# A change to a kernel

A Trainium2 kernel in Tile. Each change is traced through the code before it is run; then its result is given, and at the end why.

## The inputs

From the reference program:

~~~python
D_MODEL = 1024
BATCH = 1
SEQ = 2048
DEPTH = 1
D_MIX = D_MODEL
D_ATTN = D_MIX // 2
HEAD_DIM = 64
N_HEADS = D_ATTN // HEAD_DIM
N_KV_HEADS = 2
Q_PER_KV = N_HEADS // N_KV_HEADS
D_KV = N_KV_HEADS * HEAD_DIM
WINDOW = 128
BLOCK = 128
D_SSM = D_MIX - D_ATTN
SSM_GROUP = 16
N_SSM_GROUPS = D_SSM // SSM_GROUP
STATE = 64
D_IN = D_ATTN + 2 * D_KV + D_SSM
N_EXPERTS = 32
TOP_K = 4
D_FF = D_MODEL
SWIGLU_LIMIT = 7.0
SWIGLU_ALPHA = 1.702
EPS = 1e-6
NEG_INF = -1e30
kernel_name = "hybrid_swa_s5_moe_adaln_block"
~~~

The reference program's inputs, by name, type and shape:

~~~text
x: float32 [1, 2048, 1024]
c: float32 [1, 1024]
w_ada: float32 [1, 1024, 6144]
b_ada: float32 [1, 6144]
norm_mix: float32 [1, 1024]
w_in: float32 [1, 1024, 1280]
b_in: float32 [1, 1280]
q_norm: float32 [1, 64]
k_norm: float32 [1, 64]
sinks: float32 [1, 8]
lam_re: float32 [1, 32, 64]
lam_im: float32 [1, 32, 64]
log_dt: float32 [1, 32]
b_re: float32 [1, 32, 64, 16]
b_im: float32 [1, 32, 64, 16]
c_re: float32 [1, 32, 16, 64]
c_im: float32 [1, 32, 16, 64]
d_skip: float32 [1, 512]
w_glu: float32 [1, 512, 512]
b_glu: float32 [1, 512]
attn_out_norm: float32 [1, 512]
ssm_out_norm: float32 [1, 512]
w_out: float32 [1, 1024, 1024]
norm_ffn: float32 [1, 1024]
w_router: float32 [1, 1024, 32]
b_router: float32 [1, 32]
w_gate_up: float32 [1, 32, 1024, 2048]
b_gate_up: float32 [1, 32, 2048]
w_down: float32 [1, 32, 1024, 1024]
b_down: float32 [1, 32, 1024]
~~~

## The kernel

This version passes the check below. Parts that the changes do not touch are left out, as marked.

~~~python
import math
from contextlib import ExitStack
import numpy as np
import concourse.bass as bass
import concourse.tile as tile
from concourse import mybir
from concourse.bass import ds
from concourse._compat import with_exitstack
F32 = mybir.dt.float32
F16 = mybir.dt.float16
I32 = mybir.dt.int32
U32 = mybir.dt.uint32
# ... lines 13 to 16 left out
T = 2048
D = 1024
NT = T // 128
KD = D // 128
HQ, HKV, DH = 8, 2, 64
DQ, DKV, DU = 512, 128, 512
DIN = DQ + 2 * DKV + DU
# ... lines 24 to 74 left out
        if st in pos:
# ... lines 76 to 78 left out
        if st in pos:
# ... lines 80 to 129 left out
            p = ps.tile([128, 8, 128], F16, name="py")
# ... lines 131 to 236 left out
            py = pyL if last else [ps.tile([128, 512], F32, name="py" if t % 2 == 0 else ("pg", "pu")[h]) for h in range(2)]
# ... lines 238 to 336 left out
def hybrid_block_kernel(ctx: ExitStack, tc: tile.TileContext, a, out, dbg=None, stop=None):
# ... lines 338 to 340 left out
    at_d = nc.dram_tensor("attn_scratch", [T, 2 * DQ], F16, kind="Internal").ap()
# ... lines 342 to 357 left out
def mixer(mix: ExitStack, tc, ctx, a, out, u_d, at_d, h2s, tbl, bgd, id16, g2b, mask, rows, ex, dbg, stop):
# ... lines 359 to 364 left out
    def flat(t):
        n = len(t.shape)
        return t if n == 2 else t.rearrange("p a b -> p (a b)") if n == 3 else t.rearrange("p a b c -> p (a b c)")
# ... lines 368 to 378 left out
    def newton(pool, m, tag, fill=()):
        n = m.shape[1]
        v, y, t = (pool.tile([128, n], F32, name=tag + s) for s in "vyt")
        def other():
            if fill:
                fill.pop(0)()
        V.tensor_scalar(v, m, EPS, None, op0=OP.add)
        other()
        V.tensor_scalar(t.bitcast(I32), v.bitcast(I32), 1, None, op0=OP.logical_shift_right)
        V.tensor_scalar(v, v, -0.5, None, op0=OP.mult)
        V.tensor_scalar(y.bitcast(I32), t.bitcast(I32), -1.0, float(0x5F3759DF), op0=OP.mult, op1=OP.add)
        other()
        for _ in range(3):
            if n == 1:
                V.scalar_tensor_tensor(t, y, v, y, op0=OP.mult, op1=OP.mult)
            else:
                V.tensor_tensor(t, y, y, op=OP.mult)
                other()
                V.tensor_tensor(t, t, v, op=OP.mult)
            other()
            V.scalar_tensor_tensor(y, t, 1.5, y, op0=OP.add, op1=OP.mult)
            other()
        return y
# ... lines 402 to 428 left out
    gkb, gq, snk = TTf[:, 3840:3840 + DH], TTf[:, 3904:3904 + DH], TTf[:, 3968:3968 + HQ]
    aw = aph.enter_context(tc.tile_pool(name="aw", bufs=1))
    sc = aw.tile([128, D], F16, name="sc")
# ... lines 432 to 437 left out
    st = [dict() for _ in range(NT)]
    def load_x(i):
        if i < NT:
# ... lines 441 to 455 left out
    def small_loads():
# ... lines 457 to 465 left out
        for dst, src, n in ((gq, a["q_norm"], DH), (gkb, a["k_norm"], DH), (snk, a["sinks"], HQ)):
# ... lines 467 to 782 left out
    def transpose_x(i):
        st[i]["xT"] = []
        for q_, src in enumerate((xh, xl)):
# ... lines 786 to 788 left out
            d = aw.tile([128, KD, 128], F16, name=f"xT{q_}", bufs=2)
            (A.activation(flat(d), p, AF.Copy) if q_ == 0 else V.tensor_copy(flat(d), p))
# ... lines 791 to 799 left out
    m0 = aw.tile([128, 2], F32, name="m0")
# ... lines 801 to 808 left out
    for n, _ in enumerate(af):
# ... lines 810 to 817 left out
        if n == 6:
            rs0 = newton(aw, m0, "n0")
# ... lines 820 to 834 left out
    V.scalar_tensor_tensor(gkb, gkb, 1.0 / math.sqrt(DH), gq, op0=OP.mult, op1=OP.mult)
    prep.close()
    ap_ = aph.enter_context(tc.tile_pool(name="ap", bufs=1, side="right", reuse_waits="tile"))
    def new_ms():
        return aw.tile([128, 12], F32, name="ms", bufs=2)
# ... lines 840 to 849 left out
    def proj_q(i):
        p = proj(i, 0, 512)
        st[i]["qk"] = qk = ap_.tile([128, 10, DH], F32, name="qk")
        V.scalar_tensor_tensor(qk[:, 0:8].rearrange("p h d -> p (h d)"), p, 1 / SW, biasb[:, 0:512], op0=OP.mult, op1=OP.add)
    def proj_kv(i, ms):
# ... lines 855 to 857 left out
        sq = ap_.tile([128, 10, DH], F32, name="sq")
        A.activation(sq, qk, AF.Square, scale=1 / 8.0)
        vt = ap_.tile([128, DKV], F32, name="vt")
        V.scalar_tensor_tensor(vt, p[:, 128:256], 1 / SW, biasb[:, 640:768], op0=OP.mult, op1=OP.add)
        st[i]["vh"], st[i]["vl"] = ap_.tile([128, DKV], F16, name="vh", bufs=4), ap_.tile([128, DKV], F16, name="vl", bufs=4)
# ... lines 863 to 865 left out
    def proj_u(i):
        p = proj(i, 768, 1280)
        ut = ap_.tile([128, DU], F32, name="ut")
        V.scalar_tensor_tensor(ut, p, 1 / SW, biasb[:, 768:1280], op0=OP.mult, op1=OP.add)
        nc.sync.dma_start(u_d[i * 128:(i + 1) * 128, :], ut)
    def norm_qk(i, r10):
        qk = st[i]["qk"]
        V.tensor_tensor(qk, qk, r10[:, :, None].to_broadcast([128, 10, DH]), op=OP.mult)
        G.tensor_tensor(qk[:, 8:10], qk[:, 8:10], gkb[:, None, :].to_broadcast([128, 2, DH]), op=OP.mult)
        st[i]["qs"] = qs = ap_.tile([128, HQ, 2, DH], F16, name="qs")
        A.activation(qs[:, :, 0], qk[:, 0:8], AF.Copy)
        st[i]["ks"] = ks = ap_.tile([128, HKV, 2, 2, DH], F16, name="ks")
        for kv in range(HKV):
            kb = qk[:, 8 + kv, None, :].to_broadcast([128, 2, DH])
            G.tensor_copy(ks[:, kv, 0], kb)
            G.tensor_tensor(ks[:, kv, 1], kb, ks[:, kv, 0], op=OP.subtract)
    def split_q(i):
        qk, qs = st[i]["qk"], st[i]["qs"]
        V.tensor_tensor(qs[:, :, 1], qk[:, 0:8], qs[:, :, 0], op=OP.subtract)
    def transpose_qk(i, eng=None):
        qs, ks = st[i]["qs"], st[i]["ks"]
        pq = bank(F16)
        for h in range(HQ):
            PE.transpose(pq[:, h * 128:h * 128 + 128], qs[:, h].rearrange("p a d -> p (a d)"), id16)
        st[i]["qT"] = qT = ap_.tile([128, HQ, 128], F16, name="qT")
        (V.tensor_copy(flat(qT), pq) if eng else A.activation(flat(qT), pq, AF.Copy))
        pk = bank(F16)
        for kv in range(HKV):
            for q_ in range(2):
                PE.transpose(pk[:, (kv * 2 + q_) * 128:(kv * 2 + q_) * 128 + 128], ks[:, kv, q_].rearrange("p a d -> p (a d)"), id16)
        st[i]["kT"] = kT = ap_.tile([128, HKV, 2, 128], F16, name="kT", bufs=3)
        V.tensor_copy(flat(kT), pk[:, :512])
    def blocks(i):
        return (i - 1, i) if i else (i,)
    def scores(i):
        w_ = 128 * len(blocks(i))
        st[i]["S"] = S_ = ap_.tile([128, HQ, 256], F32, name="S")
        st[i]["mx"] = mx = aw.tile([128, HQ], F32, name="mx")
        mk = (mask if w_ == 256 else mask[:, 1:2]).rearrange("p b k -> p (b k)")
        st[i]["max"] = []
        for hh in range(HQ // 2):
            p = bank()
            for h2 in range(2):
                h = hh * 2 + h2
                for bi, b in enumerate(blocks(i)):
                    for q_ in range(2):
                        PE.matmul(p[:, h2 * 256 + bi * 128:h2 * 256 + bi * 128 + 128], st[i]["qT"][:, h], st[b]["kT"][:, h // 4, q_],
                                  start=q_ == 0, stop=q_ == 1)
            for h2 in range(2):
                h = hh * 2 + h2
                st[i]["max"].append(lambda h=h, p=p, o=h2 * 256: V.tensor_tensor_reduce(
                    out=S_[:, h, :w_], in0=p[:, o:o + w_], in1=mk, scale=1.0, scalar=snk[:, h:h + 1],
                    op0=OP.add, op1=OP.max, accum_out=mx[:, h:h + 1]))
    def softmax_max(i):
        nb = aw.tile([128, HQ], F32, name="nb")
        V.tensor_scalar(nb, st[i]["mx"], -1.0, LN, op0=OP.mult, op1=OP.add)
        es = aw.tile([128, HQ], F32, name="es")
        V.tensor_tensor(es, snk, nb, op=OP.add)
        st[i]["sm"] = nb, aw.tile([128, HQ], F32, name="den", bufs=2), es
    def softmax_exp(i):
        w_ = 128 * len(blocks(i))
        S_ = st[i]["S"]
        nb, den, es = st[i]["sm"]
        for h in range(HQ):
            A.activation(S_[:, h, :w_], S_[:, h, :w_], AF.Exp, bias=nb[:, h:h + 1], accum_out=den[:, h:h + 1])
        A.activation(es, es, AF.Exp)
    def softmax_hi(i):
        w_ = 128 * len(blocks(i))
        st[i]["p"] = ph, pl = ap_.tile([128, HQ, 256], F16, name="ph"), ap_.tile([128, HQ, 256], F16, name="pl")
        A.activation(ph[:, :, :w_], st[i]["S"][:, :, :w_], AF.Copy)
    def softmax_end(i):
        w_ = 128 * len(blocks(i))
        nb, den, es = st[i]["sm"]
        ph, pl = st[i]["p"]
        V.tensor_tensor(den, den, es, op=OP.add)
        V.reciprocal(den, den)
        V.tensor_tensor(pl[:, :, :w_], st[i]["S"][:, :, :w_], ph[:, :, :w_], op=OP.subtract)
        st[i]["den"] = den
    def transpose_p(i):
        st[i]["PT"] = {}
        for bi in range(len(blocks(i))):
            for q_, src in enumerate(st[i]["p"]):
                p = bank(F16)
                for h in range(HQ):
                    PE.transpose(p[:, h * 128:h * 128 + 128], src[:, h, bi * 128:bi * 128 + 128], id16)
                d = ap_.tile([128, HQ, 128], F16, name=f"PT{bi}{q_}")
                (A.activation(flat(d), p, AF.Copy) if q_ == 0 else V.tensor_copy(flat(d), p))
                st[i]["PT"][bi, q_] = d
    def pv(i):
        po = bank()
        nb_ = len(blocks(i))
        for h in range(HQ):
            n = 0
            for bi, b in enumerate(blocks(i)):
                for pq_, vq in PASS:
                    PE.matmul(po[:, h * 64:h * 64 + 64], st[i]["PT"][bi, pq_][:, h],
                              st[b]["vl" if vq else "vh"][:, (h // 4) * 64:(h // 4) * 64 + 64], start=n == 0, stop=n == nb_ * 3 - 1)
                    n += 1
        st[i]["po"] = po
    def pv_end(i, ms):
        po = st[i]["po"]
        st[i]["o"] = o = ap_.tile([128, 10, DH], F32, name="qk")[:, :HQ] if i == NT - 1 else ap_.tile([128, HQ, DH], F32, name="o")
        V.tensor_tensor(o, po.rearrange("p (h d) -> p h d", h=HQ), st[i]["den"][:, :, None].to_broadcast([128, HQ, DH]), op=OP.mult)
        A.activation(sc[:, :512], o.rearrange("p h d -> p (h d)"), AF.Square, scale=1 / math.sqrt(DQ), accum_out=ms)
        if "attn" in dbg:
# ... lines 971 to 977 stand in the diff
    def ada_second():
        def load(n):
            c, k0 = n // 4, n % 4 * 2
            w = g2b.rearrange("p (k d) -> p k d", k=2)
            nc.sync.dma_start(w, a["w_ada"][0, k0 * 128:k0 * 128 + 256, 2 * D + c * 512:2 * D + c * 512 + 512]
                              .rearrange("(k p) d -> p k d", p=128))
            return w
        w = load(0)
        yield
        for c in range(8):
            acc = ap_.tile([128, 512], F32, name="acc")
            for k in range(KD):
                if k == 0:
                    V.tensor_scalar(acc, w[:, 0], cs[:, 0:1], None, op0=OP.mult)
                else:
                    V.scalar_tensor_tensor(acc, w[:, k % 2], cs[:, k:k + 1], acc, op0=OP.mult, op1=OP.add)
                if k % 2 and 4 * c + k // 2 < 31:
                    w = load(4 * c + k // 2 + 1)
                    yield
            pend.append((c, acc))
            yield
            while pend:
                yield
            V.tensor_tensor(mod2[:, c * 4:c * 4 + 4], mcol[0][:, 0:4], cols[:, 48 + c * 4:52 + c * 4], op=OP.add)
            if c == 5:
                V.scalar_tensor_tensor(mod2[:, 16:24], mod2[:, 16:24], 1.0, cols[:, 16:24], op0=OP.add, op1=OP.mult)
            yield
    pend, mcol = [], [None]
    def mod_columns():
        if pend:
            c, acc = pend.pop()
            mcol[0] = pm = bank()
            for b in range(4):
                PE.matmul(pm[:, b:b + 1], acc[:, b * 128:(b + 1) * 128], ones32[:, 0:1], start=True, stop=True)
    NB = 4
    NS_ = 2 * NP // NB
    us = x4[:3]
    def y_load(hf):
        nc.sync.dma_start(yb[hf], u_d[hf * HALF:(hf + 1) * HALF, :].rearrange("(c t) d -> c t d", t=LC))
    def toeplitz():
        dv = x4[2][:, :512].rearrange("p (g h) -> p g h", h=GH)
        kt = Kt.rearrange("q p j h -> q (p j) h")
        G.tensor_tensor(dv, id32[:, None, 112:].to_broadcast([128, NG, GH]), Dc[:, :, None].to_broadcast([128, NG, GH]), op=OP.mult)
        G.tensor_tensor(kt, kt, dv, op=OP.add)
        shi, sh = x4[2][:, 512:864], xl.bitcast(F32)[:, :352]
        G.iota(shi.bitcast(I32), pattern=[[1, 352]], base=-112, channel_multiplier=-1)
        V.tensor_scalar(sh, shi.bitcast(I32), 0.0, None, op0=OP.is_equal)
        for t in range(LC):
            d = 7 - t
            px = bank()
            PE.matmul(px, sh[:, 112 + 16 * d:240 + 16 * d], Kt.rearrange("q p j h -> q (p j h)"), start=True, stop=True)
            dst, src = TT[:, :, :, t, :].rearrange("q p j h -> q (p j) h"), px.rearrange("q (g h) -> q g h", h=GH)
            (A.activation(dst, src, AF.Copy) if t % 2 else V.tensor_copy(dst, src))
            yield
    sb = [dict() for _ in range(NS_)]
    def s_load(n):
        hf, b = divmod(n, NP // NB)
        ur = x4[3].rearrange("p (g t h) -> p g t h", g=8, t=LC)
        A.activation(ur, yb[hf][:, :, b * 8 * GH:(b + 1) * 8 * GH].rearrange("p t (g h) -> p g t h", h=GH), AF.Copy)
    def s_turn(n):
        sb[n]["U"] = U = us[n % 4].rearrange("p (a j c) -> p a j c", a=NB, j=2)
        ur = x4[3].rearrange("p (g t h) -> p g t h", g=8, t=LC)
        for i2 in range(2):
            p = bank()
            for i in range(4):
                PE.transpose(p[:, i * 128:i * 128 + 128], ur[:, i2 * 4 + i].rearrange("p t h -> p (t h)"), id32)
            A.activation(U[:, i2 * 2:i2 * 2 + 2].rearrange("p a j c -> p (a j c)"), p, AF.Copy)
    ad = ada_second()
    for _ in range(8):
        next(tables)
    ms = new_ms()
    G.memset(ms, 1.0)
    square_x(2, ms[:, 10:11])
    have = lambda j: 0 <= j < NT
    def more():
        next(ad, None)
        next(tables, None)
    for i in range(NT):
        nms = new_ms()
        if i < 2 or i > NT - 5:
            G.memset(nms, 1.0)
        proj_q(i)
        if i and have(i + 1):
            split_x(i + 1)
        if have(i + 3):
            square_x(i + 3, nms[:, 10:11])
        if have(i - 1):
            transpose_qk(i - 1)
        mod_columns()
        if have(i - 3):
            pv(i - 3)
        if have(i - 2):
            softmax_end(i - 2)
        if have(i - 3):
            pv_end(i - 3, ms[:, 11:12])
        more()
        proj_kv(i, ms)
        if i and have(i + 1):
            transpose_x(i + 1)
        mxs = []
        if have(i - 1):
            scores(i - 1)
            mxs = st[i - 1]["max"]
            mxs.pop(0)()
        V.tensor_reduce(ms[:, 0:10], st[i]["sq"], axis=AX.X, op=OP.add)
        first = mxs[:4]
        y = newton(aw, ms, "nw", first)
        run(f() for f in first)
        if have(i + 2):
            gain_x(i + 2, y[:, 10:11])
            shift_x(i + 2, G)
        norm_qk(i, y[:, 0:10])
        if i >= 7:
            next(ad, None)
        run(f() for f in mxs[4:5])
        next(tables, None)
        split_q(i)
        run(f() for f in mxs[5:])
        if have(i - 1):
            softmax_max(i - 1)
        more()
        proj_u(i)
        if have(i - 2):
            transpose_p(i - 2)
        if have(i - 3):
            store_o(i - 3, y[:, 11:12])
        if have(i - 1):
            softmax_exp(i - 1)
        if have(i - 1):
            softmax_hi(i - 1)
        load_x(i + 4)
        if i == NT - 1:
            y_load(0)
        more()
        ms = nms
    tp_ = toeplitz()
    def shift(n):
        for _ in range(n):
            next(tp_, None)
    mod_columns()
    transpose_qk(15, V)
    pv(13)
    run(ad)
    run(tables)
# ... lines 1122 to 1153 stand in the diff
    if stop == "A":
        return
    op_ = outw.enter_context(tc.tile_pool(name="outw", bufs=1, reuse_waits="tile"))
    woh = [op_.tile([128, KD, D], F16, name=f"wo{q_}") for q_ in range(2)]
    bgl = op_.tile([128, DU], F32, name="bgl")
    sw = tabs.enter_context(tc.tile_pool(name="sw", bufs=2, side="right", reuse_waits="tile"))
    us.append(sw.tile([128, D], F32, name="u3", bufs=1))
    carry = [sw.tile([128, NP], F32, name=f"carry{q_}", bufs=1) for q_ in range(2)]
    bcast_load(bgl, a["b_glu"], DU, nc.sync)
    def mod_row(dst, i, h, new):
        dg = new()
        for b in range(4):
            V.tensor_scalar(dg[:, b * 128:b * 128 + 128], id32, mod2[:, i * 8 + h * 4 + b:i * 8 + h * 4 + b + 1], None, op0=OP.mult)
        yield
        pz = bank()
        PE.matmul(pz, ones32, dg[:, :512], start=True, stop=True)
        A.activation(dst[:, h * 512:h * 512 + 512], pz, AF.Copy)
    g1b = sw.tile([128, D], F32, name="g1b", bufs=1)
    bgu = xl.bitcast(F32).rearrange("p (e j q) -> p e j q", j=8, q=2)
    gcs = sw.tile([128, KD], F32, name="gcs", bufs=1)
    V.tensor_scalar(gcs, cols[:, 24:32], SW, None, op0=OP.mult)
    def wst():
        return sw.tile([128, D], F32, name="wst", bufs=3)
    def out_weight(k):
        w = wst()
        nc.sync.dma_start(w, a["w_out"][0, k * 128:(k + 1) * 128, :])
        yield
        G.tensor_tensor(w, w, g1b, op=OP.mult)
        yield
        A.activation(woh[0][:, k], w, AF.Copy, scale=gcs[:, k:k + 1])
        yield
        V.scalar_tensor_tensor(woh[1][:, k], w, gcs[:, k:k + 1], woh[0][:, k], op0=OP.mult, op1=OP.subtract)
    def glu_weight(k):
        w = wst()
        nc.sync.dma_start(w[:, :DU], a["w_glu"][0, k * 128:(k + 1) * 128, :])
        yield
        A.activation(wgh[0][:, k], w[:, :DU], AF.Copy, scale=SW)
        yield
        V.scalar_tensor_tensor(wgh[1][:, k], w[:, :DU], SW, wgh[0][:, k], op0=OP.mult, op1=OP.subtract)
    def expert_bias(h):
        b32 = wst()
        nc.sync.dma_start(b32[:E, :], a["b_gate_up"][0][:, h * D:(h + 1) * D])
        yield
        for q_ in range(2):
            p = bank()
            for j in range(4):
                PE.transpose(p[:, j * E:(j + 1) * E], b32[:E, j * 256 + q_:j * 256 + q_ + 255:2], id32[:E, :E])
            V.tensor_scalar(bgu[:, :, h * 4:h * 4 + 4, q_].rearrange("p e j -> p j e"), p[:, :4 * E].rearrange("p (j e) -> p j e", j=4),
                            float(q_), SW, op0=OP.add, op1=OP.mult)
    def empty_table():
        yield
        te = wst().bitcast(I32).rearrange("p (s c) -> p s c", c=2)
        G.memset(te[:, :, 0], T)
        G.memset(te[:, :, 1], 0)
        nc.sync.dma_start(tbl.rearrange("(p s) c -> p s c", p=128), te)
    def weights():
        g1, g2 = ([mod_row(d, i, h, wst) for h in range(2)] for d, i in ((g1b, 0), (g2b, 3)))
        o, gl, eb = [out_weight(k) for k in range(KD)], [glu_weight(k) for k in range(4)], [expert_bias(h) for h in range(2)]
        queue = [*g1, o[0], gl[0], o[1], gl[1], o[2], gl[2], o[3], gl[3], o[4], g2[0], o[5], g2[1], o[6], eb[0], o[7], eb[1], empty_table()]
        active = []
        while queue or active:
            for it in list(active):
                if next(it, 0) == 0:
                    active.remove(it)
            if queue:
                active.append(queue.pop(0))
                next(active[-1])
            yield
        nc.sync.dma_start(bgd.rearrange("e p c -> p e c"), bgu.rearrange("p e j q -> p e (j q)"))
    wts = weights()
    def s_in(n):
        b = n % (NP // NB)
        U = sb[n]["U"]
        pv_ = [bank(), bank()]
        for r in range(2):
            for i in range(NB):
                for j in range(2):
                    PE.matmul(pv_[r][j * 64:j * 64 + 64, i * 128:i * 128 + 128], FT[:, b * NB + i, r, j * 64:j * 64 + 64],
                              U[:, i, j], start=True, stop=True)
        sh3 = [128, NB, NC]
# ... lines 1234 to 1287 left out
    for n in range(NS_ + 2):
# ... lines 1289 to 1292 left out
        if n + 2 < NS_:
            s_load(n + 2)
# ... lines 1295 to 1311 left out
    ow = mix.enter_context(tc.tile_pool(name="ow", side="right", reuse_waits="tile", bufs=2))
# ... lines 1313 to 1333 left out
    tok = oc.tile([128, NT], I32, name="tok")
# ... lines 1335 to 1355 left out
    def transpose_hl(src, n, name, eng, bufs=2):
# ... lines 1357 to 1370 left out
    ot = [dict() for _ in range(NT)]
    def o_load(i):
        hf, t = divmod(i, LC)
        ot[i]["at"] = at = ow.tile([128, 2, DQ], F16, name="at")
# ... lines 1375 to 1399 left out
    def glu(i, ms):
# ... lines 1401 to 1411 left out
        A.activation(g2, ot[i]["z"], AF.Square, scale=1 / math.sqrt(DU), accum_out=ms)
    def split_m(i, rz):
        ot[i]["ms"] = m = ow.tile([128, 2, DU], F16, name="ms")
# ... lines 1415 to 1421 left out
    def square_r(i, ms):
        A.activation(ot[i]["x"], ot[i]["x2"], AF.Square, scale=1 / 32.0, accum_out=ms)
# ... lines 1424 to 1447 left out
    rs_ = [dict() for _ in range(NT // RB)]
# ... lines 1449 to 1538 left out
    have = lambda j: 0 <= j < NT
# ... lines 1540 to 1545 left out
    for i in range(-1, NT):
        ms = new_oms()
        if not (have(i + 1) and have(i - 1)):
            G.memset(ms, 1.0)
        ge = gelu(i + 3) if have(i + 3) else none
        gl = glu(i + 1, ms[:, 0:1]) if have(i + 1) else none
# ... lines 1552 to 1556 left out
        if have(i):
            ot[i]["po"] = [bank(), bank()]
            out_half(i, 0, ot[i]["aT"])
            ot[i]["mT"] = transpose_hl(ot[i]["ms"], 4, "mT", "va")
        if have(i - 2):
            split_h(i - 2)
        if have(i - 1):
            square_r(i - 1, ms[:, 1:2])
# ... lines 1565 to 1580 left out
        if have(i + 1) or have(i - 1):
            y = newton(ow, ms, "no", [lambda: step(sr)])
# ... lines 1583 to 1597 left out
    a_, b_ = NT - 2, NT - 1
    sr = [start_rows(i, "xo", 3) for i in range(NT - 4, NT)]
    ms = new_oms()
    V.memset(ms, 1.0)
    choose(NT // RB - 2)
    gains(NT // RB - 2, V)
    square_r(b_, ms[:, 1:2])
    y = newton(ow, ms, "no")
# ... lines 1606 to 1608 left out
    place(NT // RB - 2)
    scatter(NT - 4)
    scatter(NT - 3)
# ... lines 1612 to 1619 left out
    choose(NT // RB - 1)
    place(NT // RB - 1)
    scatter(NT - 2)
    scatter(NT - 1)
    step(ex)
    step(ex)
    gains(NT // RB - 1, V)
# ... lines 1627 to 1685 left out
~~~

## The check

Each version is built for the chip and then run in the instruction-level simulator with its race detector on. The run must end, and the outputs must be finite and agree with the reference within bounds. A version can fail by a data race, a semaphore race, a deadlock, NaN or inf, wrong values, a read of memory that it has not written, or a refusal by the build. The simulator fills memory that was never written with NaN and refuses most reads of bytes that still belong to an earlier tile. Tile gives a tile its slot at its first write; tiles of one tag take their slots in the order in which the code first writes them, while other ready work may be reordered; a deadlock over slots is found when the kernel is built.

## Change 1, to the kernel above

~~~diff
--- before.py
+++ after.py
@@ -971,7 +971,8 @@
             nc.sync.dma_start(dbg["attn"][i * 128:(i + 1) * 128, :], o.rearrange("p h d -> p (h d)"))
     def store_o(i, ro):
         of = st[i]["o"].rearrange("p h d -> p (h d)")
-        ao = ap_.tile([128, 2, DQ], F16, name="ao")
+        ao = ap_.tile([128, HQ, 2, DH], F16, name="qs") if i == NT - 1 else ap_.tile([128, 2, DQ], F16, name="ao")
+        ao = flat(ao).rearrange("p (q d) -> p q d", q=2)
         A.activation(ao[:, 0], of, AF.Copy, scale=ro)
         V.scalar_tensor_tensor(ao[:, 1], of, ro, ao[:, 0], op0=OP.mult, op1=OP.subtract)
         nc.sync.dma_start(at_d[i * 128:(i + 1) * 128, :], ao.rearrange("p q d -> p (q d)"))
@@ -1122,32 +1123,29 @@
     pv_end(13, ms[:, 11:12])
     shift(1)
     scores(15)
-    softmax_end(14)
-    y = newton(aw, ms, "nw", st[15]["max"])
     run(m() for m in st[15]["max"])
     softmax_max(15)
     y_load(1)
+    softmax_exp(15)
+    softmax_end(14)
     transpose_p(14)
-    softmax_exp(15)
     softmax_hi(15)
     shift(2)
-    store_o(13, y[:, 11:12])
-    softmax_end(15)
+    store_o(13, newton(aw, ms[:, 11:12], "ny"))
+    s_load(0)
     pv(14)
     shift(2)
-    transpose_p(15)
-    s_load(0)
     ms = new_ms()
     pv_end(14, ms[:, 0:1])
-    shift(1)
+    store_o(14, newton(aw, ms[:, 0:1], "ny"))
+    softmax_end(15)
+    transpose_p(15)
+    pv(15)
+    shift(3)
+    pv_end(15, ms[:, 1:2])
     s_turn(0)
     s_load(1)
-    pv(15)
-    shift(2)
-    pv_end(15, ms[:, 1:2])
-    y = newton(aw, ms[:, 0:2], "ny")
-    store_o(14, y[:, 0:1])
-    store_o(15, y[:, 1:2])
+    store_o(15, newton(aw, ms[:, 1:2], "ny"))
     if "u" in dbg:
         nc.sync.dma_start(dbg["u"], u_d)
     aph.close()
~~~

### Trace

1. The diff in order.
 - `store_o`: tile 15's `ao` is taken under tag "qs" with shape [128, 8, 2, 64] F16; tiles 0 to 14 keep "ao". Both are viewed as [128, 2, 512].
 - `softmax_end(14)` moves from before the max reductions of tile 15 to after `softmax_exp(15)`. The 12-column "nw" newton goes. Tags concerned: "S", "es", "den", "ph", "pl".
 - `transpose_p(14)` now follows `softmax_exp(15)` and `softmax_end(14)`.
 - `store_o(13)` uses a one-column newton, tag "ny", on `ms[:, 11:12]`. `s_load(0)` moves up.
 - `store_o(14)` moves ahead of `softmax_end(15)`, with its own "ny" newton on column 0.
 - `softmax_end(15)`, `transpose_p(15)` and `pv(15)` follow; `shift(3)` replaces later shifts; `store_o(15)` has a third "ny" newton.

2. Shape of the new `ao`. `flat` on a 4-D tile uses "p a b c -> p (a b c)": 8*2*64 = 1024 elements. "p (q d) -> p q d" with q=2 gives [128, 2, 512]. In the other branch 2*512 = 1024 comes back to the same view. The store writes `at_d[i*128:(i+1)*128, :]`, 1024 columns wide (2*DQ). Halves 0 and 1 are contiguous as before, so the DRAM layout is unchanged.

3. Is the "qs" slot free for tile 15? qs(15) is written by `norm_qk(15)` and `split_q(15)`, and read by `split_q(15)` and by `transpose_qk(15, V)`, which stands before the hunk. Nothing printed reads it after that. The slot is 8*2*64*2 = 2048 bytes per partition, what the new tile needs. No tag grows.

4. The source of `store_o(15)`: `o` is `ap_.tile([128, 10, DH], F32, name="qk")[:, :HQ]`, first written by `pv_end(15)`. qk(15) was last read by `split_q(15)` in the loop. That slot is free, and distinct from "qs".

5. Does S(15) collide with S(14)? "S" has one slot: `ap_` has bufs=1 and the tile call has no bufs. `scores(15)` itself writes only PSUM and makes lambdas. `run(m() for m in st[15]["max"])` first writes S(15). The last reader of S(14) is `softmax_end(14)`: `V.tensor_tensor(pl..., st[i]["S"]..., ph..., op=OP.subtract)`. In the old text that reader came first; now it comes after the eight reductions, `softmax_max(15)` and `softmax_exp(15)`. The reductions must therefore wait for an instruction written later, on the same engine. The bytes are safe, since S(15) gets no slot until S(14) is released. What is left is a possible deadlock.

6. Is there a cycle? The inputs of `softmax_end(14)` are den(14) and es(14) from `softmax_exp(14)`, S(14), and ph(14) from `softmax_hi(14)`; all were issued in loop trip i=15. Its output pl(14) needs pl(13) released; `transpose_p(13)` in trip 15 was the last reader, and PT(13) is consumed by `pv(13)` before the hunk, whose first statement is `pv_end(13, ...)`. Nothing it needs depends on S(15), es(15) or nb(15). The dependency graph is acyclic. VectorE's own queue is strict FIFO once emitted, so if the emitted order followed the text it would hang. The slot is assigned while ordering, however, and ready work may go ahead of an instruction that has no slot. `softmax_end(14)` is ready and can be emitted before the first reduction.

7. The same question for "es", one slot in `aw`. `softmax_max(15)` writes es(15) before `softmax_end(14)` reads es(14) in the text. The release again depends only on the ready `softmax_end(14)`, so both stalls end on one instruction. "nb": nb(14) was last read by `softmax_exp(14)`. "mx": mx(14) was last read by `softmax_max(14)`. "den" has two slots: den(15) needs den(13), last read by `pv_end(13)` at the head of the hunk.

8. Could PSUM close a cycle while the reductions stall? `scores(15)` holds four banks until they run. `softmax_end(14)` touches only SBUF, so it needs no bank. The definition of `bank` is left out, but release of S(14) cannot depend on it.

9. ph, pl and PT. `softmax_hi(15)` writes ph(15) after `transpose_p(14)` reads ph(14). `softmax_end(15)` writes pl(15) after the same transposes. `transpose_p(15)` writes PT after `pv(14)` read PT(14). All three are in text order.

10. Values under "ny". `newton` with n = 1 takes `V.scalar_tensor_tensor(t, y, v, y, mult, mult)`: y*v*y, the same product as the two-instruction form. v is [128, 1] F32, legal as a pointer scalar. Column 11 comes from `pv_end(13, ms[:, 11:12])`. In the new `ms`, which is not memset, column 0 is written by `pv_end(14)` and column 1 by `pv_end(15)`; each newton reads only its written column. No NaN byte is read.

11. Reuse of "ny". y for 14 is first written after both readers of y for 13 in `store_o(13)`; likewise y for 15. "ao" for 14 waits for the DMA of 13 through the slot. "o" for 14 is written in `pv_end(14)`, after `store_o(13)` read o(13). These follow the text, so no reordering is even needed.

12. Dropped "nw" newton: its y served only `store_o(13, y[:, 11:12])`. The eight reductions it interleaved are run by the generator that stays, so none is lost. Later printed uses of `y` assign it anew.

13. Toeplitz trips: old 1+2+2+1+2 = 8; new 1+2+2+3 = 8. `d = 7 - t` implies eight trips, so all TT columns are still written. `s_turn(0)` stays after `s_load(0)` and before `s_load(1)`, so x4[3] is read before it is overwritten. `y_load(0)` was issued in trip 15. x4[2] belongs to toeplitz; `s_turn(0)` writes x4[0].

14. PSUM in the tail: po(15) stays open across three `px` banks, where old po(14) stayed open across two `px` and four transpose banks. Fewer are open now. Each is read by VectorE or ScalarE under Tile's tracked dependencies.

15. Weighing. The one serious spot is S(15) and es(15) being written in the text before `softmax_end(14)` frees their slots. It is a text-order inversion without a cycle, and the ready `V.tensor_tensor(pl...)` that releases S(14) closes it provided it is brought forward. The remaining risk is a slot deadlock at build. The forecast is a pass, with D as the alternative.

Verdict before the run: it passes the check (chance of passing: 66 in 100).

### Result

The version deadlocked.

~~~text
DeadlockException: Deadlock detected!
Tile S_6116 (needed by I-6154, InstCustomDveAnt from kernel.py::916) is waiting for a slot of tag 'S' (without tag= or offset=, a tile's tag is its name) of pool 'ap' (bufs=1); all of that tag's slots are held by S_5866.
If the tiles on a line above must be live at the same time, raise bufs= for their tag or give some of them another tag.
  line 1680, in kernel: with _tile.TileContext(nc) as tc:
~~~

## Trying a fix

Step 5 found it: I-6154, tile 15's reduction, needs S_6116 while S_5866, tile 14's, holds the one "S" slot until `softmax_end(14)`. Step 6's rescue by reordering fails. The repair writes that reader before the reductions; this also frees step 7's "es".

~~~diff
--- before.py
+++ after.py
@@ -1124,9 +1124,9 @@
     shift(1)
     scores(15)
+    softmax_end(14)
     run(m() for m in st[15]["max"])
     softmax_max(15)
     y_load(1)
     softmax_exp(15)
-    softmax_end(14)
     transpose_p(14)
     softmax_hi(15)
~~~

The last readers of S(14) and es(14) now stand before the first writes of S(15) and es(15). Its inputs come from trip 15, and `transpose_p(13)` has already read pl(13), so it needs nothing later. No tile grows. The "qs" reuse, the "ny" chains and the eight toeplitz steps remain in text order. A hidden risk is the left-out `bank` rotation or the earlier `s_load(0)`, but neither printed order closes a cycle. Chance of passing: 90 in 100.

The patched version passed the check.

The run confirms that with `softmax_end(14)` written before the reductions, the build and the simulated check succeed, with the "qs" reuse and the three "ny" newtons kept; it was not run on a chip. The patch cures the fault for the check. It gives up one part of the change: that call's place after `softmax_exp(15)`. With one "S" slot the reductions could not have started before `softmax_end(14)` had read S(14) in any case. By the code, a place before `scores(15)` would also serve.

## Why change 1 failed

The rule is that inside `with tc.manual_schedule():`, where each engine issues in the order written, a one-slot tag's last reader has to be written before the next tile's first write when both run on the same engine. It follows from `S_ = ap_.tile([128, HQ, 256], F32, name="S")`, which passes no `bufs=`, in a pool with `bufs=1`, and from the build not bringing the later VectorE subtraction past the blocked reduction. The `with tc.manual_schedule():` line that held the scheduler to text order is not printed, and no run tried the same order with the reader on another engine, so the limit to one engine is inferred. Before the change, `softmax_end(14)` stood ahead of the reductions.

On a chip. The build stops while the instructions are being ordered, so no program exists and nothing reaches a chip.

On a chip. The build stops while the instructions are being ordered, so no program exists and nothing reaches a chip.

The trace in hindsight. Step 5 found the inversion and the exact pair, and step 7 a second on "es". Step 6 lost the case: it noted that a hang follows "if the emitted order followed the text", then closed with "`softmax_end(14)` is ready and can be emitted before the first reduction". That turned "other ready work may be reordered" into a promise that the scheduler would take a later VectorE instruction past one waiting for a slot. No printed line supports the promise. An acyclic data graph was taken as enough, without the edge from text order on the shared engine.

The text alone showed the risk: the `run(m() ...)` line precedes `softmax_end(14)`, "S" has one slot, and the version before the change had the call first. Step 7 rested on the same readiness, and its "both stalls end on one instruction" is false: es(14) is last read by the `den` addition in `softmax_end(14)` and S(14) by the `pl` subtraction. Step 15 repeated the closure with "provided it is brought forward", a condition never tested. The inversion on "es" is gone from the patched version as well; whether it alone would have blocked was not run.

To carry over. When a change inside `with tc.manual_schedule():` moves the last reader of a one-slot tag below the next tile's first write, and both run on the same engine, count it as a build deadlock; permission to reorder ready work is no proof that the reader will be brought forward.
